# A change to a kernel

A Trainium2 kernel in raw Bass. Each change is traced through the code before it is run; then its result is given, and at the end why.

## The inputs

From the reference program:

~~~python
D_MODEL = 1024
BATCH = 1
SEQ = 256
DEPTH = 1
DEC_BATCH = 1
DEC_SEQ = 1024
PAST_LEN = 128
N_ATT_HEADS = 16
N_KV_GROUPS = 4
ATT_HEAD_DIM = D_MODEL // N_ATT_HEADS
ATT_WIDTH = N_ATT_HEADS * ATT_HEAD_DIM
KV_WIDTH = N_KV_GROUPS * ATT_HEAD_DIM
WINDOW = 128
BLOCK = 128
N_MLSTM_HEADS = 4
MLSTM_WIDTH = D_MODEL
MLSTM_HEAD_DIM = MLSTM_WIDTH // N_MLSTM_HEADS
CHUNK = 128
FORGET_BIAS = 3.0
D_FF = 2816
CONV_WIDTH = 3
EPS = 1e-6
SPLIT_SIZES = (ATT_WIDTH, KV_WIDTH, KV_WIDTH,
               MLSTM_WIDTH, MLSTM_WIDTH, MLSTM_WIDTH, MLSTM_WIDTH,
               2 * N_MLSTM_HEADS, 2 * N_MLSTM_HEADS, 2 * D_MODEL)
IN_WIDTH = int(sum(SPLIT_SIZES))
SPLIT_POINTS = tuple(int(c) for c in np.cumsum(SPLIT_SIZES)[:-1])
kernel_name = "hybrid_bidir_mlstm_swa_encoder"
F32 = jnp.float32
_drawn_inputs = setup_inputs
def setup_inputs(seed: int = 0) -> dict:
    key = jax.random.key(seed)
    ks = jax.random.split(key, 20)
    nrm = lambda k, shape, s: jax.random.normal(k, shape, F32) * s
    gain = lambda k, n: 1.0 + nrm(k, (DEPTH, n), 0.05)
    return {
        "x_prompt": nrm(ks[0], (BATCH, SEQ, D_MODEL), 1.0),
        "x_sample": nrm(ks[1], (DEC_BATCH, DEC_SEQ, D_MODEL), 1.0),
        "pre_mix_norm": gain(ks[2], D_MODEL),
        "w_in": nrm(ks[3], (DEPTH, D_MODEL, IN_WIDTH), D_MODEL ** -0.5),
        "b_in": nrm(ks[4], (DEPTH, IN_WIDTH), 0.02),
        "attn_sink": nrm(ks[5], (DEPTH, N_ATT_HEADS), 0.5),
        "mlstm_norm": gain(ks[6], MLSTM_WIDTH),
        "w_att_branch": nrm(ks[7], (DEPTH, ATT_WIDTH, D_MODEL), ATT_WIDTH ** -0.5),
        "w_mlstm_branch": nrm(ks[8], (DEPTH, MLSTM_WIDTH, D_MODEL), MLSTM_WIDTH ** -0.5),
        "w_out": nrm(ks[9], (DEPTH, D_MODEL, D_MODEL), D_MODEL ** -0.5),
        "post_mix_norm": gain(ks[10], D_MODEL),
        "pre_ffn_norm": gain(ks[11], D_MODEL),
        "w_ffn_up": nrm(ks[12], (DEPTH, D_MODEL, 2 * D_FF), D_MODEL ** -0.5),
        "ffn_conv_w": nrm(ks[13], (DEPTH, CONV_WIDTH, D_FF), CONV_WIDTH ** -0.5),
        "ffn_conv_b": nrm(ks[14], (DEPTH, D_FF), 0.02),
        "w_ffn_down": nrm(ks[15], (DEPTH, D_FF, D_MODEL), D_FF ** -0.5),
        "post_ffn_norm": gain(ks[16], D_MODEL),
    }
def setup_inputs(seed=0):
    import zlib
    import numpy as np
    out = dict(_drawn_inputs(seed))
    spreads = {}
    factors = {'attn_sink': 7.523, 'ffn_conv_b': 4.97}
    for name, (base, spread) in spreads.items():
        noise = np.random.default_rng([zlib.crc32(name.encode()), seed]).standard_normal(out[name].shape)
        drawn = base * np.exp(spread * noise) if base else spread * noise
        out[name] = __import__('jax').numpy.asarray(drawn.astype(out[name].dtype))
    for name, factor in factors.items():
        out[name] = (out[name] * factor).astype(out[name].dtype)
    return out
~~~

## The kernel

This version passes the check below. Parts that the changes do not touch are left out, as marked.

~~~python
import numpy as np
import concourse.bass as bass
from concourse import mybir
F32 = mybir.dt.float32
F32R = mybir.dt.float32r
ALU = mybir.AluOpType
ACT = mybir.ActivationFunctionType
AX = mybir.AxisListType
P = 128
D = 1024
KT = D // P
SEQ_A, SEQ_B = 256, 1024
T = SEQ_A + SEQ_B
NB = T // P
NB_A = SEQ_A // P
HEADS = 4
DH = 256
HD = 64
# ... lines 19 to 24 left out
WIN = HALF + 2
BIG = 1e30
C_MQ, C_MK, C_AQ, C_AKV, C_G, C_IF = 0, 8, 16, 24, 28, 44
C_PRE, C_MLN, C_POSTMIX, C_PREFFN, C_POSTFFN = 45, 53, 61, 69, 77
C_CW, C_CB = 85, 85 + 3 * FT
NCOL = C_CB + FT
M_UNITS, A_UNITS = 8, 7
U_B = 1 + HEADS * (M_UNITS + A_UNITS)
W_MB, W_OUT = U_B, U_B + 2 * KT
W_UP = W_OUT + KT
W_DOWN = W_UP + 2 * FT
B_MB, B_AB, B_OUT = 0, KT, (2 * KT, 3 * KT)
B_UP = (4 * KT, 7 * KT + 2 * FT)
# ... lines 38 to 43 stand in the diff
M_BESIDE = [[2 * j + 4, 2 * j + 5] for j in range(NB - 2)] + [[20], [21]]
TURN_BANK = [6, 7, 5]
CHUNKS = [(0, 512), (512, 1024), (1024, T)]
WCH = [(0, 322), (322, WIN)]
OCH = [(0, HALF // 2), (HALF // 2, HALF)]
ACH = [(0, 432), (432, 864), (864, T)]
POOL_ADDS = (1, 3, 5)
FZ = 14
def m_unit(h, k):
    return 1 + (M_UNITS + A_UNITS) * h + k
def a_unit(h, k):
    return 1 + (M_UNITS + A_UNITS) * h + M_UNITS + k
def dram_unit(p):
# ... lines 57 to 62 left out
    last = [("if", 0, 2)]
# ... lines 64 to 75 left out
    last = {}
# ... lines 77 to 81 left out
        last[bank] = (eng, count[eng])
    return out, count
GROUPS, GROUP_COUNT = group_tables()
def lin(f, h):
    if isinstance(h, int):
        return f(h)
    a, b = f(0), f(1)
    assert f(2) == 2 * b - a
    return h * (b - a) + a if b != a else a
def build(nc, w, xt, cols, bvo, sink, outs):
    zo = nc.dram_tensor("zo_scratch", (HEADS, NB, P, DH), F32).ap()
# ... lines 93 to 102 left out
    def at(name, off, shape, dt=F32):
        return nc.alloc_sbuf_tensor_at(name, shape, dt, offset=base + off)
# ... lines 105 to 114 left out
    v_tok = at("v_tok", 143360, [P, NB, DH + 1])
    h_acc = at("h_acc", 153664, [P, NB, DH])
    c_st = at("c_st", 163904, [P, 2, 2, DH + 1])
# ... lines 118 to 126 left out
    ident = at("ident", 188512, [P, P])
    mask = at("mask", 189024, [P, 2, P])
    absrel = at("absrel", 190048, [P, 3 * P])
    tokcol = at("tokcol", 191584, [P, 4, 2 * HEADS * NB])
    decay = at("decay", 193376, [P, 2 * HEADS * NB])
    slope8 = at("slope8", 193792, [P, 16])
    sinks = at("sinks", 193856, [P, 16])
    bias_vo = at("bias_vo", 194240, [P, 2 * DH])
    ex = [at("ex_0", 196288, [P, 2, P]), at("ex_1", 187488, [P, 2, P])]
    qw = at("qw", 197312, [P, 2, 2, P])
    wk = at("wk", 199392, [P, 2, DH])
    v_hl = [at("v_hl_a", 196288, [P, 6, 2, HD], F32R), at("v_hl_b", 207584, [P, NB - 6, 2, HD], F32R)]
    kk_h = at("kk_h", 183392, [P, T], F32R)
    kk_l = at("kk_l", 178272, [P, T], F32R)
# ... lines 141 to 147 stand in the diff
    HC_AQ, HC_AKV, HC_G, HC_MLN, HC_MQ, HC_MK = 20, 22, 23, 27, 30, 32
    colt = at("colt", 212096, [P, NCOL + 2])
    eps_col = colt[:, NCOL:NCOL + 1]
    one_col = colt[:, NCOL + 1:NCOL + 2]
    xs = at("xs", 122880, [P, KT, T])
    sq0 = at("sq0", 168032, [P, 2, T])
    rs0 = at("rs0", 178272, [P, T])
    ones0 = at("ones0", 196288, [P, P])
    r_if = at("r_if", 203008, [P, T])
    r_li = at("r_li", 158784, [P, T])
    r_f = at("r_f", 163904, [P, T])
    r_b = at("r_b", 169024, [P, T])
    r_m = at("r_m", 174144, [P, T])
# ... lines 161 to 163 left out
    r80 = at("r80", 184512, [P, 4, P])
# ... lines 165 to 192 left out
    ps = nc.alloc_psum_tensor("ps", [P, 8, 512], F32)
    def sem(name):
        return nc.alloc_semaphore(name)
# ... lines 196 to 202 left out
    s_cstp = sem("consts_pool")
# ... lines 204 to 223 left out
    p_exp = sem("rows80_exp")
    p_w = sem("inter_rows_stored")
    p_col = sem("cols_transposed")
    p_tc = sem("tokcol_ready")
    m_sel = sem("m_head_columns")
    a_sel = sem("a_next_head_columns")
    m_bw = [sem("m_rows_landed0"), sem("m_rows_landed1")]
    m_um = sem("m_rows_masked")
    m_x = sem("m_exp")
    m_sc = sem("m_scores_and_keys_turned")
    m_ev = sem("m_scores_and_keys_kept")
    m_a = sem("m_weights")
    m_q = sem("m_query_scaled")
    m_wk = sem("m_wk")
    m_nd = sem("m_numden")
# ... lines 239 to 245 stand in the diff
    m_y = sem("m_y_transposed")
    s_ym = sem("ym_stored")
    m_ye = sem("m_y_evacuated")
    a_avt = sem("a_v_transposed")
    a_av = sem("a_v_tokens")
    a_kh = sem("a_keys_hi")
    a_kl = sem("a_keys_lo")
    a_qh = sem("a_query_hi")
    a_ql = sem("a_query_lo")
    a_s_done = sem("a_scores")
    a_m = sem("a_max")
    a_x = sem("a_exp")
    a_p = sem("a_probs")
# ... lines 259 to 319 left out
    def v_block(blk):
        return v_hl[0][:, blk] if blk < 6 else v_hl[1][:, blk - 6]
    def tiles_before(j):
        return sum(len(kblocks(n)) for n in range(j))
    def chunk_of(d, i):
        return i if d == 0 else NB - 1 - i
    def fresh(d, i):
        c = chunk_of(d, i)
        lo, hi = seq_of(c)
        return c == (lo if d == 0 else hi - 1)
    def updates(d, i):
        return i + 1 < NB and not fresh(d, i + 1)
    def updates_to(d, i):
# ... lines 333 to 338 stand in the diff
    with ctx_block as block:
        @block.sync
        def _(sp):
            for c, (a, b) in enumerate(CHUNKS):
                sp.dma_start(xs[:, :, a:b], xt[:, :, a:b].rearrange("k p t -> p k t")).then_inc(s_xl[c], 16)
                if c == 0:
                    sp.dma_start(unit_raw[:, 0], w[0:1].rearrange("o p (k c) -> (o p) k c", c=P)
                                 ).then_inc(s_unit[0], 16)
            sp.dma_start(colt[:, 0:NCOL], cols[:]).then_inc(s_cols, 16)
            sp.dma_start(sinks[:], sink[0:1, :].to_broadcast([P, 16])).then_inc(s_cols, 16)
            def load(unit_of, h):
                n1 = unit_of(1 if not isinstance(h, int) else h)
                slot = n1 % SLOTS
                if n1 >= SLOTS:
                    sp.wait_ge(d_done, lin(lambda k: GROUPS[LAST_GROUP[unit_of(k) - SLOTS]][0] + 1, h))
                sp.dma_start(unit_raw[:, slot], w[bass.ds(lin(unit_of, h), 1)]
                             .rearrange("o p (k c) -> (o p) k c", c=P)).then_inc(s_unit[slot], 16)
            def store_gate(k, h):
                for c, (a, b) in enumerate(CHUNKS):
                    pos = k * 3 + c
                    sp.wait_ge(ev_act, lin(lambda hh: GROUPS[("A", hh, pos)][3], h))
                    sp.dma_start(gs[bass.ds(h * 4 + k, 1), :, a:b].rearrange("o p t -> (o p) t"),
                                 g_st[:, pos % 2, 0:b - a]).then_inc(s_gs[pos % 2], 16)
            def store_o(h):
                for blk in range(NB):
                    sp.wait_ge(ev_dve, lin(lambda k: GROUPS[("M", k, 12 + blk)][3], h))
                    sp.dma_start(zo[bass.ds(h, 1), blk].rearrange("o p t -> (o p) t"),
                                 o_st[:, blk % 2, :]).then_inc(s_os[blk % 2], 16)
            def m_loads(h, gates_h):
                for k in range(M_UNITS):
# ... lines 369 to 371 left out
                    if k == 3:
                        if gates_h is not None:
                            sp.wait_ge(ev_dve, lin(lambda hh: NB * (hh + 1), gates_h))
                        sp.dma_start(bias_vo[:], bvo[bass.ds(h + 1, 1), :].to_broadcast([P, 2 * DH])
# ... lines 376 to 386 left out
            sp.dma_start(bias_vo[:], bvo[0:1, :].to_broadcast([P, 2 * DH])).then_inc(s_bvo, 16)
# ... lines 388 to 402 left out
            sp.dma_start(r80[0:2 * HEADS * NB], by_chunk[2:6].rearrange("q r t -> r q t")).then_inc(p_80, 16)
# ... lines 404 to 410 left out
            def load_b(p, i=None, step=0):
                src = w[dram_unit(p):dram_unit(p) + 1] if i is None else w[bass.ds(i * step + dram_unit(p), 1)]
# ... lines 413 to 463 left out
            with sp.Fori(0, KT // 2) as i:
                for g in range(6):
                    s, (a, b) = g // 3, ACH[g % 3]
                    sp.wait_ge(b_mix, i * 6 + (3 * KT + g - 1))
                    for n, src in enumerate((gs[bass.ds(i * 4 + s, 1), :, a:b], mb_d[bass.ds(i * 2 + s, 1), :, a:b])):
# ... lines 469 to 522 left out
        def _(pool):
            nc.gpsimd.memset(ident[:], 0.0)
            nc.gpsimd.memset(mask[:], 0.0)
            nc.gpsimd.memset(one_col, 1.0)
# ... lines 527 to 529 left out
            nc.gpsimd.affine_select(out=ident[:], in_=ident[:], compare_op=ALU.not_equal, fill=1.0, base=0,
# ... lines 531 to 533 left out
            nc.gpsimd.affine_select(out=mask[:, 1], in_=mask[:, 1], compare_op=ALU.is_ge, fill=-BIG, base=0,
                                    pattern=[[-1, P]], channel_multiplier=1).then_inc(s_cstp, 1)
            def split(slot, rslot):
                nc.gpsimd.tensor_tensor(ring_h[:, :, slot * P:(slot + 1) * P], raw[:, rslot],
                                        one_col.unsqueeze(2).to_broadcast([P, KT, P]), ALU.mult)
# ... lines 539 to 542 left out
            def take(unit_of, h):
                slot = unit_of(1 if not isinstance(h, int) else h) % SLOTS
                pool.wait_ge(s_unit[slot], lin(lambda k: 16 * (unit_of(k) // SLOTS + 1), h))
                nc.gpsimd.tensor_tensor(unit_h[:, slot], unit_raw[:, slot],
                                        one_col.unsqueeze(2).to_broadcast([P, KT, P]), ALU.mult)
# ... lines 548 to 562 left out
            def scale_queries(i, h):
                if i > 1:
                    pool.wait_ge(m_nd, lin(lambda k: NB * k + i, h))
                for d in range(2):
                    if not fresh(d, i):
                        c = chunk_of(d, i)
                        last = nc.gpsimd.tensor_tensor(qw[:, d], mq_t[:, :, c * P:(c + 1) * P],
                                                       bw[:, i % 2, d, 1].unsqueeze(1).to_broadcast([P, 2, P]),
                                                       ALU.mult)
                last.then_inc(m_q, 1)
            def scale_keys(i, h):
# ... lines 574 to 578 left out
                for d in range(2):
                    if updates(d, i):
                        c = chunk_of(d, i)
                        last = nc.gpsimd.tensor_tensor(wk[:, d].rearrange("p (e t) -> p e t", e=2),
                                                       mk_t[:, :, c * P:(c + 1) * P],
                                                       tcol(3, d, h, c).unsqueeze(2).to_broadcast([P, 2, P]),
                                                       ALU.mult)
# ... lines 586 to 645 left out
        def rstd_half(act, number, width, bank):
            act.wait_ge(n_sum, number)
            for c, (a, b) in enumerate(WCH if width == WIN else OCH):
                nc.scalar.activation(rs[:, a:b], ps[:, bank + c, 0:b - a], ACT.Ln, bias=eps_col, scale=1.0 / D)
            act.drain()
            nc.scalar.activation(rs[:, 0:width], rs[:, 0:width], ACT.Exp, scale=-0.5).then_inc(n_rs, 1)
        def halves_act(act):
            act.wait_ge(b_done, 3 * KT)
            for k in range(KT):
                act.wait_ge(s_yar[k], 16)
                nc.scalar.activation(yh[:, k], ya_raw[:, YA_AT[k]], ACT.Identity).then_inc(b_hi, 1)
            with act.Fori(0, KT // 2) as i:
                for g in range(6):
# ... lines 659 to 661 left out
                    nc.scalar.activation(ga, ga, ACT.Tanh, scale=0.5).then_inc(b_ga, 1)
# ... lines 663 to 678 left out
            def h2_hi(g, k):
                act.wait_ge(n_h2, k + 1) if g == 0 else act.wait_ge(s_h2r, 16)
                nc.scalar.activation(h2_h[:, k], h2_raw[:, k], ACT.Identity).then_inc(n_hh, 1)
# ... lines 682 to 759 left out
        def _(act):
# ... lines 761 to 770 left out
            for c, (a, b) in enumerate(CHUNKS):
                act.wait_ge(s_sqm, (c + 1) * KT)
                nc.scalar.activation(rs0[:, a:b], ps[:, 2 + c, 0:b - a], ACT.Ln, bias=eps_col, scale=1.0 / D)
                act.drain()
                nc.scalar.activation(rs0[:, a:b], rs0[:, a:b], ACT.Exp, scale=-0.5).then_inc(s_rs, 1)
                for k in range(KT):
# ... lines 777 to 779 left out
                    nc.scalar.activation(ht_h[:, k, a:b], xs[:, k, a:b], ACT.Identity).then_inc(s_xh, 1)
            def evac(key_of, h, dst, bias, scale=1.0, func=ACT.Identity, rows=slice(0, P)):
# ... lines 782 to 785 left out
                return nc.scalar.activation(dst, src, func, bias=bias, scale=scale)
            for c, (a, b) in enumerate(CHUNKS):
                evac(lambda k, c=c: ("if", 0, c), 0, r_if[:, a:b], colt[:, C_IF:C_IF + 1]).then_inc(ev_act, 1)
            def evac_m(g, h, shift=0):
                a, b = CHUNKS[g % 3]
                u = g // 3
                dst = (mq_t if u < 2 else mk_t)[:, u % 2, a:b]
                col = (HC_MQ if u < 2 else HC_MK) + u % 2
                if g == 0:
                    act.wait_ge(a_sel, lin(lambda k: k + shift + 1, h))
                evac(lambda k: ("M", k + shift, g), h, dst, hc[:, col:col + 1],
                     1.0 if u < 2 else DH ** -0.5).then_inc(ev_act, 1)
            act.drain()
            for g in range(3):
                evac_m(g, 0)
            act.wait_ge(p_abs, 1)
# ... lines 802 to 816 stand in the diff
                    act.dma_start(bw[:, i % 2, d], rows_d[0:2, bass.ds(h + (4 * d + shift), 1), c * P:(c + 1) * P]
                                  .rearrange("q o t -> o q t").to_broadcast([P, 2, P])).then_inc(m_bw[i % 2], 16)
            act.wait_ge(p_w, 16)
            act.wait_ge(p_col, 1)
            for i in range(2):
                load_rows(i, 0)
            def evac_a(g, h):
                a, b = CHUNKS[g % 3]
                u = g // 3
                if u < 4:
                    if g >= 2:
                        act.wait_ge(s_gs[g % 2], lin(lambda k: 16 * (6 * k + g // 2), h))
                    evac(lambda k: ("A", k, g), h, g_st[:, g % 2, 0:b - a],
# ... lines 830 to 840 left out
                         rows=slice(HD, P)).then_inc(ev_act, 1)
            def exponents(i, h):
                act.wait_ge(m_um, lin(lambda k: NB * k + i + 1, h))
                if i >= 2:
                    act.wait_ge(m_nd, lin(lambda k: NB * k + i - 1, h))
                for d in range(2):
                    last = nc.scalar.activation(ex[i % 2][:, side(d, i)], bw[:, i % 2, d, 0], ACT.Exp,
                                                bias=tcol(0, d, h, chunk_of(d, i)))
                last.then_inc(m_x, 1)
            def keep_scores(i, h):
                act.wait_ge(m_sc, lin(lambda k: NB // 2 * k + i + 1, h))
                nc.scalar.activation(s_sv[:, i], ps[:, 2, 0:2 * P].rearrange("p (c t) -> p c t", c=2), ACT.Copy)
                nc.scalar.activation(mk_t.rearrange("p e (c t) -> p c e t", t=P)[:, i:NB - i:NB - 1 - 2 * i],
# ... lines 854 to 863 stand in the diff
                keep_scores(0, h)
                evac_a(0, h)
# ... lines 866 to 871 stand in the diff
                    if i + 2 < NB:
# ... lines 873 to 886 stand in the diff
                    evac_m(0, h, 1)
                split_keys(h)
# ... lines 889 to 901 stand in the diff
                act.drain()
                nc.scalar.activation(small[:, 10:12], small[:, 8:10], ACT.Exp, scale=-0.5)
                act.drain()
                for d in range(2):
                    c = chunk_of(d, i)
                    last = nc.scalar.activation(h_acc[:, c], h_acc[:, c], ACT.Copy, scale=small[:, 10 + d:11 + d])
                last.then_inc(m_yn, 1)
            def finish_y(i, h):
                act.wait_ge(m_y, lin(lambda k: 5 * k + i - 4, h))
                if i > 5:
                    act.wait_ge(s_ym, lin(lambda k: 32 * (5 * k + i - 5), h))
                for dt in range(2):
                    last = nc.scalar.activation(y_st[:, dt], ps[:, 7, 256 * dt:256 * dt + 256]
                                                .rearrange("p (c t) -> p c t", c=2), ACT.Copy,
                                                scale=hc[:, HC_MLN + dt:HC_MLN + dt + 1])
                last.then_inc(m_ye, 1)
                act.wait_ge(m_ye, lin(lambda k: 5 * k + i - 4, h))
                for d in range(2):
                    c = chunk_of(d, i)
                    act.dma_start(ym_d.rearrange("(h e p) t -> h p e t", e=2, p=P)
                                  [bass.ds(h, 1), :, :, c * P:(c + 1) * P].rearrange("o p e t -> (o p) e t"),
                                  y_st[:, :, d, :]).then_inc(s_ym, 16)
            def exps(j, h):
# ... lines 925 to 927 left out
                for r in range(QPG):
                    nc.scalar.activation(prob[:, r, a:b], prob[:, r, a:b], ACT.Exp, bias=small[:, 20 + r:21 + r],
                                         scale=HD ** -0.5, accum_out=small[:, 24 + r:25 + r])
                nc.scalar.activation(small[:, 32:36], small[:, 28:32], ACT.Exp).then_inc(a_x, 1)
            def evac_pt(j, h):
                act.wait_ge(a_t, lin(lambda k: NB * k + j + 1, h))
                for n in range(len(kblocks(j))):
                    nc.scalar.activation(prob_h[:, n], ps[:, TURN_BANK[n], :], ACT.Identity).then_inc(a_pt, 1)
            def split_keys(h):
                act.drain()
                act.wait_ge(a_avt, lin(lambda k: k + 1, h))
                nc.scalar.activation(kk_h[:], kk_t[:], ACT.Identity).then_inc(a_kh, 1)
            def split_query(j, h):
# ... lines 941 to 944 left out
                for odd in range(2):
                    rows = slice(HD * odd, HD * odd + HD)
                    last = nc.scalar.activation(q_st[j > 0][rows, odd], aq_t[rows, :, j * P:(j + 1) * P], ACT.Identity)
# ... lines 948 to 954 left out
            def store_o(j, h):
                act.wait_ge(a_o, lin(lambda k: NB * k + j + 1, h))
                act.dma_start(ya_d.rearrange("(h r p) t -> h p r t", r=QPG, p=HD)
                              [bass.ds(h, 1), :, :, j * P:(j + 1) * P].rearrange("o p r t -> (o p) r t"),
                              ya_st[:]).then_inc(s_ya, 16)
            def gate_tanh(n):
                a, b = CHUNKS[n % 3]
                act.wait_ge(s_gw[n % 3], 16 * (n // 3 + 1))
                nc.scalar.activation(gw[:, a:b], gw[:, a:b], ACT.Tanh, scale=0.5).then_inc(b_gt, 1)
            def ym_hi(*tiles):
                for k in tiles:
                    act.wait_ge(s_ymr[k], 16)
                    nc.scalar.activation(yh[:, k], ym_raw[:, k], ACT.Identity).then_inc(b_hi, 1)
            def attend(h, dense):
                if dense:
                    evac_m(1, h, 1)
                split_query(1, h)
                if dense:
                    evac_m(M_FIRST[0], h, 1)
                exps(0, h)
                if dense:
                    for g in M_FIRST[1:]:
                        evac_m(g, h, 1)
# ... lines 978 to 980 left out
                for j in range(NB):
# ... lines 982 to 992 left out
                    for g in M_BESIDE[j]:
                        if dense and g < 12:
                            evac_m(g, h, 1)
# ... lines 996 to 1019 left out
        def _(dve):
            V = nc.vector
            V.memset(ones0[:], 1.0)
            V.memset(eps_col, EPS).then_inc(s_cst, 1)
            for r in range(16):
                V.memset(slope8[:, r:r + 1], -(2.0 ** (-8.0 * (r + 1) / 16)) * HD ** 0.5)
            dve.wait_ge(s_cstp, 1)
            V.scalar_tensor_tensor(absrel[:], absrel[:], -1.0, absrel[:], ALU.mult, ALU.max)
            dve.drain()
            V.tensor_scalar(g_st[:, 0, 0:3 * P], absrel[:], float(P), BIG, ALU.is_gt, ALU.mult)
# ... lines 1030 to 1032 left out
            V.tensor_scalar(colt[:, C_MK:C_MK + 8], colt[:, C_MK:C_MK + 8], DH ** -0.5, None, ALU.mult)
# ... lines 1034 to 1036 left out
            for c, (a, b) in enumerate(CHUNKS):
                dve.wait_ge(s_rs, c + 1)
                for k in range(KT + 1):
                    if k < KT:
                        V.scalar_tensor_tensor(xs[:, k, a:b], xs[:, k, a:b], colt[:, C_PRE + k:C_PRE + k + 1],
                                               rs0[:, a:b], ALU.mult, ALU.mult).then_inc(s_xn, 1)
# ... lines 1043 to 1048 left out
            V.memset(v_tok[:, :, DH:DH + 1], 1.0)
# ... lines 1050 to 1061 left out
            V.scalar_tensor_tensor(r_b[0:36], r_f[0:36], -1.0, r_f[0:36], ALU.mult, ALU.max).then_inc(p_abs, 1)
# ... lines 1063 to 1065 left out
            V.tensor_tensor_scan(r_b[0:4], r_rst[0:4], r_f[0:4], 0.0, ALU.mult, ALU.add)
            V.tensor_tensor_scan(r_b[32:36][:, ::-1], r_rst[32:36][:, ::-1], r_f[32:36][:, ::-1], 0.0,
                                 ALU.mult, ALU.add)
# ... lines 1069 to 1081 left out
            ulast = small[:, 40:50]
# ... lines 1083 to 1090 left out
                            r_li[0:36].rearrange("p (c t) -> p c t", t=P),
                            ulast[0:36].unsqueeze(2).to_broadcast([36, NB, P]), ALU.add)
            V.tensor_scalar(r_m[0:36], r_m[0:36], -1.0, None, ALU.mult).then_inc(p_args, 1)
            def evac_vo(blk, h, shift=0):
                dve.wait_ge(d_done, lin(lambda k: GROUPS[("M", k + shift, 12 + blk)][0] + 1, h))
                if blk == 0:
                    dve.wait_ge(s_bvo, lin(lambda k: 16 * (k + shift + 1), h))
                if blk >= 2:
                    dve.wait_ge(s_os[blk % 2], lin(lambda k: 16 * (5 * (k + shift) + blk // 2), h))
                elif shift:
                    dve.wait_ge(s_os[blk % 2], lin(lambda k: 16 * 5 * (k + shift), h))
                bank = (12 + blk) % 2
                V.tensor_tensor(v_tok[:, blk, 0:DH], ps[:, bank, 0:DH], bias_vo[:, 0:DH], ALU.add)
# ... lines 1104 to 1112 stand in the diff
                dve.wait_ge(m_x, lin(lambda k: NB * k + i + 1, h))
                kept = s_sv[:, min(i, NB - 1 - i)]
                V.tensor_tensor(ex[i % 2][:], ex[i % 2][:], kept, ALU.mult).then_inc(m_a, 1)
            def state(d, i, h):
                if not updates(d, i):
                    return
                dve.wait_ge(m_cu[d], lin(lambda k: 8 * k + updates_to(d, i), h))
                src = ps[:, 5:7, 0:DH + 1]
                if fresh(d, i):
                    last = V.tensor_copy(c_st[:, d], src)
                else:
                    last = V.scalar_tensor_tensor(
                        c_st[:, d], c_st[:, d], decay[:, bass.ds(h * NB + (d * HEADS * NB + chunk_of(d, i)), 1)], src,
                        ALU.mult, ALU.add)
                last.then_inc(m_c[d], 1)
            def normalise_h(i, h):
                ch = [chunk_of(d, i) for d in range(2)]
                dve.wait_ge(m_nd, lin(lambda k: NB * k + i + 1, h))
                V.scalar_tensor_tensor(small[:, 4:6], ps[:, 3:5, DH], -1.0, hc[:, 2 * i:2 * i + 2], ALU.mult, ALU.max)
                dve.drain()
                V.tensor_tensor(small[:, 0:2], ps[:, 3:5, DH], small[:, 4:6], ALU.max)
                dve.drain()
                V.reciprocal(small[:, 2:4], small[:, 0:2])
                dve.drain()
                for d in range(2):
                    if i < 5:
                        last = V.tensor_scalar(h_acc[:, ch[d]], ps[:, 3 + d, 0:DH], small[:, 2 + d:3 + d], None,
                                               ALU.mult)
                    else:
# ... lines 1142 to 1157 stand in the diff
                dve.drain()
                V.tensor_copy(hc[:, 0:2 * NB:2], tokcol[:, 2, bass.ds(h * NB, NB)])
                V.tensor_copy(hc[:, 1:2 * NB:2][:, ::-1], tokcol[:, 2, bass.ds(h * NB + HEADS * NB, NB)])
                V.tensor_copy(hc[:, HC_AQ:HC_AQ + 2], colt[:, bass.ds(h * 2 + C_AQ, 2)])
                V.tensor_copy(hc[:, HC_AKV:HC_AKV + 1], colt[:, bass.ds(h + C_AKV, 1)])
                V.tensor_copy(hc[:, HC_G:HC_G + 4], colt[:, bass.ds(h * 4 + C_G, 4)])
                V.tensor_copy(hc[:, HC_MLN:HC_MLN + 2], colt[:, bass.ds(h * 2 + C_MLN, 2)]).then_inc(m_sel, 1)
                if dense:
                    next_columns(h + 1)
                weights(0, h)
# ... lines 1168 to 1178 stand in the diff
                dve.wait_ge(a_s_done, lin(lambda k: NB * k + j + 1, h))
                flat = ps[:, 2:5, :].rearrange("p b t -> p (b t)")
                if j > 0:
                    dve.wait_ge(a_t, lin(lambda k: NB * k + j, h))
                for r in range(QPG):
                    V.scalar_tensor_tensor(prob[:, r, a:b], absrel[:, a:b], slope8[:, bass.ds(h * QPG + r, 1)],
                                           flat[:, S_AT[r] + a:S_AT[r] + b], ALU.mult, ALU.add)
                dve.drain()
                V.tensor_reduce(small[:, 16:20], prob[:, :, a:b], AX.X, ALU.max)
            def exp_bias(j, h):
                dve.drain()
                V.scalar_tensor_tensor(small[:, 16:20], sinks[:, bass.ds(h * QPG, QPG)], HD ** 0.5, small[:, 16:20],
                                       ALU.mult, ALU.max)
                dve.drain()
                V.tensor_scalar(small[:, 20:24], small[:, 16:20], -(HD ** -0.5), None, ALU.mult)
                dve.drain()
                V.tensor_tensor(small[:, 28:32], sinks[:, bass.ds(h * QPG, QPG)], small[:, 20:24],
                                ALU.add).then_inc(a_m, 1)
            def normalise(j, h):
# ... lines 1198 to 1200 left out
                V.tensor_tensor(small[:, 36:40], small[:, 32:36], small[:, 24:28], ALU.add)
                dve.drain()
                V.reciprocal(small[:, 36:40], small[:, 36:40])
                dve.drain()
                for r in range(QPG):
                    last = V.tensor_scalar(prob[:, r, a:b], prob[:, r, a:b], small[:, 36 + r:37 + r], None, ALU.mult)
                last.then_inc(a_p, 1)
            def next_columns(h):
                V.tensor_copy(hc[:, HC_MQ:HC_MQ + 2], colt[:, bass.ds(h * 2 + C_MQ, 2)])
                V.tensor_copy(hc[:, HC_MK:HC_MK + 2], colt[:, bass.ds(h * 2 + C_MK, 2)]).then_inc(a_sel, 1)
            def gate_product(n):
# ... lines 1212 to 1214 left out
                V.scalar_tensor_tensor(gw[:, a:b], gw[:, a:b], 1.0, ps[:, n % 2, 0:b - a], ALU.add, ALU.mult
                                       ).then_inc(b_mix, 1)
            def split_values(h):
                dve.wait_ge(a_avt, lin(lambda k: k + 1, h))
                for n, blocks in enumerate((6, NB - 6)):
                    src = ps[:, 5 + n, 0:blocks * HD].rearrange("p (c e) -> p c e", c=blocks)
                    V.tensor_scalar(v_hl[n][:, :, 0], src, 1.0, None, ALU.mult)
                    dve.drain()
                    last = V.tensor_tensor(v_hl[n][:, :, 1], src, v_hl[n][:, :, 0].bitcast(F32), ALU.subtract)
                last.then_inc(a_av, 1)
            def split_query(j, h):
                dve.wait_ge(a_qh, lin(lambda k: NB * k + j + 1, h))
                for odd in range(2):
                    rows, other = slice(HD * odd, HD * odd + HD), slice(HD - HD * odd, P - HD * odd)
                    last = V.tensor_tensor(q_st[j > 0][other, odd], aq_t[rows, :, j * P:(j + 1) * P],
                                           q_st[j > 0][rows, odd].bitcast(F32), ALU.subtract)
                last.then_inc(a_ql, 1)
            def split_probs(j, h):
# ... lines 1233 to 1235 left out
                for n in range(len(kblocks(j))):
                    dve.wait_ge(a_pt, lin(lambda k: tiles_before(NB) * k + tiles_before(j) + n + 1, h))
                    last = V.tensor_tensor(prob_l[:, n], ps[:, TURN_BANK[n], :], prob_h[:, n].bitcast(F32),
# ... lines 1239 to 1244 left out
            def attend(h, dense):
# ... lines 1246 to 1255 left out
                for j in range(NB):
# ... lines 1257 to 1263 left out
                    for blk in vo[:1]:
                        evac_vo(blk, h, 1)
# ... lines 1266 to 1272 left out
                    for blk in vo[1:]:
                        evac_vo(blk, h, 1)
# ... lines 1275 to 1292 left out
            with dve.Fori(0, KT // 2) as i:
                for g in range(6):
# ... lines 1295 to 1299 left out
                    V.scalar_tensor_tensor(ga, ga, 1.0, ps[:, g, 0:b - a], ALU.add, ALU.mult)
# ... lines 1301 to 1303 left out
                    hi = mg_h[:, bass.ds(i * 2 + s, 1), a:b].rearrange("p o t -> p (o t)")
                    lo = mg_l[:, bass.ds(i * 2 + s, 1), a:b].rearrange("p o t -> p (o t)")
                    V.tensor_scalar(hi, ga, 0.5, None, ALU.mult)
                    dve.drain()
                    V.scalar_tensor_tensor(lo, ga, 0.5, hi.bitcast(F32), ALU.mult, ALU.subtract)
# ... lines 1309 to 1324 left out
            def residual(g, k):
                V.scalar_tensor_tensor(x1[g][:, k], x1[g][:, k], colt[:, C_POSTMIX + k:C_POSTMIX + k + 1], rs[:],
                                       ALU.mult, ALU.mult)
                dve.drain()
                V.tensor_tensor(x1[g][:, k], x1[g][:, k], xr[g][:, k], ALU.add).then_inc(n_x1, 1)
            def h2_value(g, k):
                V.scalar_tensor_tensor(xr[g][:, k], x1[g][:, k], colt[:, C_PREFFN + k:C_PREFFN + k + 1], rs[:],
                                       ALU.mult, ALU.mult).then_inc(n_h2, 1)
# ... lines 1333 to 1350 left out
            def up_tile(half, i, s, f_hi, f_lo):
# ... lines 1352 to 1358 left out
                else:
                    col = lambda n: colt[:, bass.ds(i * 2 + (C_CW + n * FT + s), 1)]
                for a, b, o in segments:
                    V.tensor_scalar(cv[:, a:b], a_s[:, o + 1:o + 1 + b - a], col(1), col(3), ALU.mult, ALU.add)
                dve.drain()
                for a, b, o in segments:
                    V.scalar_tensor_tensor(cv[:, a:b], a_s[:, o:o + b - a], col(0), cv[:, a:b], ALU.mult, ALU.add)
                dve.drain()
                for a, b, o in segments:
                    last = V.scalar_tensor_tensor(cv[:, a:b], a_s[:, o + 2:o + 2 + b - a], col(2), cv[:, a:b],
                                                  ALU.mult, ALU.add)
# ... lines 1370 to 1372 left out
                for c, (a, b) in enumerate(OCH):
                    V.tensor_tensor(fs[:, a:b], fs[:, a:b], ps[:, 4 * s + 2 + c, 0:b - a], ALU.mult)
                dve.drain()
                V.tensor_scalar(f_hi, fs[:], 1.0, None, ALU.mult)
                dve.drain()
                V.tensor_tensor(f_lo, fs[:], f_hi.bitcast(F32), ALU.subtract).then_inc(c_fl, 1)
            def final(half, k):
                V.scalar_tensor_tensor(yo[half][:, k], yo[half][:, k], colt[:, C_POSTFFN + k:C_POSTFFN + k + 1],
                                       rs[:, 0:HALF], ALU.mult, ALU.mult)
                dve.drain()
                V.tensor_tensor(yo[half][:, k], yo[half][:, k], xo[half][:, k], ALU.add).then_inc(e_y, 1)
            for half in range(2):
# ... lines 1385 to 1425 left out
                with dve.Fori(FZ // 2, FT // 2) as i:
                    for s in range(2):
                        f_hi, f_lo = [f_x[:, bass.ds(i * 2 + (s - FZ), 1), part, :].rearrange("p o t -> p (o t)")
# ... lines 1429 to 1437 left out
            for k in range(KT):
                if k in POOL_ADDS:
                    V.scalar_tensor_tensor(yo[1][:, k], yo[1][:, k], colt[:, C_POSTFFN + k:C_POSTFFN + k + 1],
                                           rs[:, 0:HALF], ALU.mult, ALU.mult).then_inc(e_yn, 1)
# ... lines 1442 to 1444 left out
        def _(pe):
# ... lines 1446 to 1448 left out
            def dense(out_ap, slot, rhs, kts=KT, k_first=0, first=True, last=True, before=None):
                hi, lo = rhs
                for k in range(kts):
# ... lines 1452 to 1460 left out
                    ins = mm(out_ap, wl, hi(k + k_first), start=False, stop=last and k == kts - 1)
                return ins
# ... lines 1463 to 1479 left out
            def vo_group(blk, h, shift=0):
                g = 12 + blk
                if blk == 0:
                    pe.wait_ge(s_split, lin(lambda k: m_unit(k + shift, 7) + 1, h))
                bank_free(pe, lambda k: ("M", k + shift, g), h)
                t = slice(blk * P, (blk + 1) * P)
                for k in range(KT):
                    mm(ps[:, g % 2, :], ht_h[:, k, t], unit_h[:, 0:4, k], start=k == 0, stop=False)
                    mm(ps[:, g % 2, :], ht_h[:, k, t], unit_l[:, 0:4, k], start=False, stop=False)
                    ins = mm(ps[:, g % 2, :], ht_l[:, k, t], unit_h[:, 0:4, k], start=False, stop=k == KT - 1)
                ins.then_inc(d_done, 1)
            def m_dense(g, h, shift=0):
                if g < 12:
                    unit_group("M", g // 3, g % 3, h, shift)
                else:
                    vo_group(g - 12, h, shift)
            sum_squares(0)
            for c, (a, b) in enumerate(CHUNKS):
                if c + 1 < len(CHUNKS):
                    sum_squares(c + 1)
                if c == 0:
                    pe.wait_ge(s_split, 1)
                if c == 2:
                    pe.wait_ge(ev_act, 1)
                def ht_tile(k):
                    pe.wait_ge((s_htd, s_htp)[k % 2], c * KT // 2 + k // 2 + 1)
# ... lines 1506 to 1517 stand in the diff
                    pe.wait_ge(ev_act, lin(lambda k: GROUPS[("M", k, 11)][3], h))
                else:
                    pe.wait_ge(m_ev, lin(lambda k: NB // 2 * k + i, h))
                for n, c in enumerate((i, NB - 1 - i)):
                    t = slice(c * P, (c + 1) * P)
                    for dt in range(2):
                        nc.tensor.transpose(ps[:, 7, 256 * n + P * dt:256 * n + P * dt + P], mk_t[:, dt, t], ident[:])
                    for dt in range(2):
                        ins = mm(ps[:, 2, P * n:P * n + P], mk_t[:, dt, t], mq_t[:, dt, t], start=dt == 0, stop=dt == 1)
                ins.then_inc(m_sc, 1)
            def m_numden(i, h):
                if i == 0:
                    pe.wait_ge(ev_dve, lin(lambda k: GROUPS[("M", k, 21)][3], h))
# ... lines 1531 to 1533 left out
                for d in range(2):
                    if not fresh(d, i):
                        pe.wait_ge(m_c[d], lin(lambda k: 8 * k + updates_to(d, i - 1), h))
                        for dt in range(2):
                            mm(ps[:, 3 + d, 0:DH + 1], qw[:, d, dt], c_st[:, d, dt], start=dt == 0, stop=False)
                pe.wait_ge(m_a, lin(lambda k: NB * k + i + 1, h))
                for d in range(2):
                    ins = mm(ps[:, 3 + d, 0:DH + 1], ex[i % 2][:, side(d, i)], v_tok[:, chunk_of(d, i)],
                             start=fresh(d, i), stop=True)
                ins.then_inc(m_nd, 1)
            def m_update(d, i, h):
# ... lines 1545 to 1552 left out
                for dt in range(2):
                    ins = mm(ps[:, 5 + dt, 0:DH + 1], wk[:, d, dt * P:(dt + 1) * P], v_tok[:, chunk_of(d, i)],
                             start=True, stop=True)
                ins.then_inc(m_cu[d], 1)
            def m_turn(i, h):
                pe.wait_ge(m_yn, lin(lambda k: 5 * k + i - 4, h))
                if i > 5:
                    pe.wait_ge(m_ye, lin(lambda k: 5 * k + i - 5, h))
                for d in range(2):
                    for dt in range(2):
                        ins = nc.tensor.transpose(ps[:, 7, 256 * dt + P * d:256 * dt + P * d + P],
                                                  h_acc[:, chunk_of(d, i), dt * P:(dt + 1) * P], ident[:])
                ins.then_inc(m_y, 1)
            def turn_values(h):
                for c in range(NB):
                    bank, at_c = (5, c) if c < 6 else (6, c - 6)
                    ins = nc.tensor.transpose(ps[:, bank, at_c * HD:(at_c + 1) * HD],
                                              av_t[HD:P, c * P:(c + 1) * P], ident[HD:P, HD:P])
                ins.then_inc(a_avt, 1)
# ... lines 1572 to 1598 left out
            def a_scores(j, h):
# ... lines 1600 to 1606 left out
                for r in range(QPG):
                    lo = S_AT[r] + a
                    while lo < S_AT[r] + b:
                        hi = min(S_AT[r] + b, (lo // 512 + 1) * 512)
                        k0 = (j - 1) * P + lo - S_AT[r]
                        for n, keys in enumerate((kk_h, kk_l)):
                            ins = mm(ps[:, 2 + lo // 512, lo % 512:lo % 512 + hi - lo], q_st[j > 0][:, r % 2, r // 2],
                                     keys[:, k0:k0 + hi - lo], start=n == 0, stop=n == 1)
                        lo = hi
                ins.then_inc(a_s_done, 1)
            def a_turn(j, h):
# ... lines 1618 to 1621 left out
                for n, blk in enumerate(kb):
                    o = (blk - j + 1) * P
# ... lines 1624 to 1627 left out
                    for r in range(QPG):
                        ins = nc.tensor.transpose(ps[:, TURN_BANK[n], r * P:(r + 1) * P], prob[:, r, o:o + P], ident[:])
                ins.then_inc(a_t, 1)
                if len(kb) < 3 and j + 1 < NB:
                    a_scores(j + 1, h)
            def a_values(j, h):
# ... lines 1634 to 1637 left out
                for n, blk in enumerate(kb):
                    vals = v_block(blk).rearrange("p s e -> p (s e)")
                    mm(ps[:, 5, :], vals, prob_h[:, n], start=n == 0, stop=False)
                    ins = mm(ps[:, 5, :], vals, prob_l[:, n], start=False, stop=n == len(kb) - 1)
                ins.then_inc(a_v, 1)
# ... lines 1643 to 1693 left out
            def two_chunks(bank0, slot, hi, lo, chunks, **kw):
                for c, (a, b) in enumerate(chunks):
                    ins = dense(ps[:, bank0 + c, 0:b - a], slot, (lambda k: hi(k)[:, a:b], lambda k: lo(k)[:, a:b]),
                                **kw)
                return ins
            def feature_sum(st, m, bank):
                pe.wait_ge(q_acc[st], 14 * (m + 1))
                for c, (a, b) in enumerate(WCH if st_width(st, m) == WIN else OCH):
                    ins = mm(ps[:, bank + c, 0:b - a], ones[:], acc[st][:, a:b], start=True, stop=True)
                ins.then_inc(n_sum, 1)
# ... lines 1704 to 1770 left out
def pack_units(w_in, w_att, w_mlstm, w_out, w_up, w_down):
# ... lines 1772 to 1782 left out
    for h in range(HEADS):
        c = h * DH
# ... lines 1785 to 1802 left out
def pack_cols(b_in, pre, mln, postmix, preffn, postffn, conv_w, conv_b):
# ... lines 1804 to 1814 left out
    for h in range(HEADS):
        for o in (off_g, off_g + D):
            col += [b_in[o + h * DH:o + h * DH + P], b_in[o + h * DH + P:o + (h + 1) * DH]]
# ... lines 1818 to 1824 left out
def kernel(x_prompt, x_sample, pre_mix_norm, w_in, b_in, attn_sink, mlstm_norm, w_att_branch, w_mlstm_branch,
# ... lines 1826 to 1834 left out
    bv, bo = bi[0, off_mv:off_mv + D].reshape(HEADS, DH), bi[0, off_mv + D:off_mv + 2 * D].reshape(HEADS, DH)
# ... lines 1836 to 1851 left out
~~~

## The check

Each version is built for the chip and then run in the instruction-level simulator with its race detector on. The run must end, and the outputs must be finite and agree with the reference within bounds. A version can fail by a data race, a semaphore race, a deadlock, NaN or inf, wrong values, a read of memory that it has not written, or a refusal by the build. The simulator fills memory that was never written with NaN and refuses most reads of bytes that still belong to an earlier tile.

## Change 1, to the kernel above

~~~diff
--- before.py
+++ after.py
@@ -38,6 +38,7 @@
 B_DOWN = (B_UP[0] + 2 * FT, B_UP[1] + 2 * FT)
 B_END = B_DOWN[1] + 3 * KT
 S_AT = [3 * P * r for r in range(4)]
+COLS_AT = 5
 A_TAKE = [0, 1, 3, 4, 6]
 A_STEP = [[1]] + [[2 * i, 2 * i + 1] for i in range(1, 8)] + [[16], [17]]
 M_FIRST = [2, 3]
@@ -141,7 +142,7 @@
     q_st = [at("q_st_first", 205536, [P, 2, 2, P], F32R), at("q_st", 209632, [P, 2, 2, P], F32R)]
     g_st = at("g_st", 201440, [P, 2, 512])
     o_st = at("o_st", 205536, [P, 2, DH])
-    o_ld = at("o_ld", 207584, [P, 2, DH])
+    o_ld = [at("o_ld_even", 205536, [P, 2, DH]), at("o_ld_odd", 207584, [P, 2, DH])]
     y_st = at("y_st", 209632, [P, 2, 2, P])
     small = at("small", 211680, [P, 64])
     hc = at("hc", 211936, [P, 40])
@@ -239,7 +240,7 @@
     m_h = sem("m_numden_read")
     m_cu = [sem("m_update_fwd"), sem("m_update_bwd")]
     m_c = [sem("m_state_fwd"), sem("m_state_bwd")]
-    m_ol = sem("m_o_loaded")
+    m_ol = [sem("m_o_loaded_even"), sem("m_o_loaded_odd")]
     m_ze = sem("m_o_exp")
     m_ss = sem("m_gated")
     m_yn = sem("m_normed")
@@ -333,6 +334,8 @@
         return sum(updates(d, n) for n in range(i + 1))
     def side(d, i):
         return int(chunk_of(d, i) >= NB // 2)
+    def o_loads(i, h):
+        return (3 * h + (i - 5) // 2 + 1) if i % 2 else (2 * h + (i - 6) // 2 + 1)
     def tcol(q, d, h, c):
         return tokcol[:, q, bass.ds(h * NB + (d * HEADS * NB + c), 1)]
     ctx_block = nc.Block()
@@ -802,15 +805,13 @@
             nc.scalar.activation(r_b[0:36], r_b[0:36], ACT.Exp, scale=-1.0)
             act.drain()
             nc.scalar.activation(r_b[0:36], r_b[0:36], ACT.Ln, bias=1.0).then_inc(p_ln, 1)
-            for g in range(3, 9):
+            for g in range(3, 12):
                 evac_m(g, 0)
             act.wait_ge(p_80, 32)
             nc.scalar.activation(r80[0:80, 1:4], r80[0:80, 1:4], ACT.Exp)
             nc.scalar.activation(decay[:], decay[:], ACT.Exp).then_inc(p_exp, 1)
             act.wait_ge(p_exp, 1)
             act.dma_start(rows_d[1].rearrange("r (c t) -> (r c) t", t=P), r80[0:80, 1]).then_inc(p_w, 16)
-            for g in range(9, 12):
-                evac_m(g, 0)
             def load_rows(i, h, shift=0):
                 for d in range(2):
                     c = chunk_of(d, i)
@@ -854,10 +855,11 @@
                                      ps[:, 7, :].rearrange("p (c e t) -> p c e t", c=2, e=2),
                                      ACT.Copy).then_inc(m_ev, 1)
             def output_gate(i, h):
-                act.wait_ge(m_ol, lin(lambda k: 32 * (5 * k + i - 4), h))
-                nc.scalar.activation(o_ld[:], o_ld[:], ACT.Exp, scale=-1.0)
+                o = o_ld[i % 2]
+                act.wait_ge(m_ol[i % 2], lin(lambda k: 32 * o_loads(i, k), h))
+                nc.scalar.activation(o[:], o[:], ACT.Exp, scale=-1.0)
                 act.drain()
-                nc.scalar.activation(o_ld[:], o_ld[:], ACT.Identity, bias=one_col).then_inc(m_ze, 1)
+                nc.scalar.activation(o[:], o[:], ACT.Identity, bias=one_col).then_inc(m_ze, 1)
             def mlstm(h, dense):
                 act.wait_ge(m_sel, lin(lambda k: k + 1, h))
                 exponents(0, h)
@@ -866,6 +868,8 @@
                 for i in range(NB):
                     if i + 1 < NB:
                         exponents(i + 1, h)
+                    if 5 <= i + 1 < NB:
+                        output_gate(i + 1, h)
                     if i > 5:
                         finish_y(i - 1, h)
                     evac_a(A_STEP[i][0], h)
@@ -873,14 +877,12 @@
                         load_rows(i + 2, h)
                     if i + 1 < NB // 2:
                         keep_scores(i + 1, h)
-                    if i >= 5:
-                        output_gate(i, h)
                     for g in A_STEP[i][1:]:
                         evac_a(g, h)
                     if i >= 5:
                         rstd(i, h)
-                    if i >= 4 and i < NB - 1:
-                        load_o(i + 1, h)
+                    if 3 <= i < NB - 2:
+                        load_o(i + 2, h)
                 for g in range(18, 21):
                     evac_a(g, h)
                 if dense:
@@ -889,13 +891,13 @@
                 split_query(0, h)
                 finish_y(NB - 1, h)
             def load_o(i, h):
-                if i > 5:
-                    act.wait_ge(m_yn, lin(lambda k: 5 * k + i - 5, h))
+                if i > 6:
+                    act.wait_ge(m_ss, lin(lambda k: 5 * k + i - 6, h))
                 for s in range(2):
                     act.wait_ge(s_os[s], lin(lambda k: 16 * 5 * (k + 1), h))
                 for d in range(2):
-                    act.dma_start(o_ld[:, d, :], zo[bass.ds(h, 1), chunk_of(d, i)]
-                                  .rearrange("o p t -> (o p) t")).then_inc(m_ol, 16)
+                    act.dma_start(o_ld[i % 2][:, d, :], zo[bass.ds(h, 1), chunk_of(d, i)]
+                                  .rearrange("o p t -> (o p) t")).then_inc(m_ol[i % 2], 16)
             def rstd(i, h):
                 act.wait_ge(m_ss, lin(lambda k: 5 * k + i - 4, h))
                 nc.scalar.activation(small[:, 8:10], small[:, 6:8], ACT.Ln, bias=eps_col, scale=1.0 / DH)
@@ -1104,9 +1106,10 @@
                 V.tensor_tensor(o_st[:, blk % 2], ps[:, bank, DH:2 * DH], bias_vo[:, DH:2 * DH],
                                 ALU.add).then_inc(ev_dve, 1)
             for blk in range(NB):
+                if blk == COLS_AT:
+                    dve.wait_ge(p_col, 1)
+                    V.tensor_copy(tokcol[:], ps[:, 2, 0:320].rearrange("p (q r) -> p q r", q=4)).then_inc(p_tc, 1)
                 evac_vo(blk, 0)
-            dve.wait_ge(p_col, 1)
-            V.tensor_copy(tokcol[:], ps[:, 2, 0:320].rearrange("p (q r) -> p q r", q=4)).then_inc(p_tc, 1)
             def weights(i, h):
                 if i < NB // 2:
                     dve.wait_ge(m_ev, lin(lambda k: NB // 2 * k + i + 1, h))
@@ -1142,16 +1145,18 @@
                         last = V.scalar_tensor_tensor(h_acc[:, ch[d]], ps[:, 3 + d, 0:DH], small[:, 2 + d:3 + d],
                                                       h_acc[:, ch[d]], ALU.mult, ALU.add)
                 last.then_inc(m_h, 1)
+            def gate_ahead(i, h):
+                dve.wait_ge(m_ze, lin(lambda k: 5 * k + i - 4, h))
+                V.reciprocal(o_ld[i % 2][:], o_ld[i % 2][:])
             def gated(i, h):
                 ch = [chunk_of(d, i) for d in range(2)]
-                dve.wait_ge(m_ze, lin(lambda k: 5 * k + i - 4, h))
-                V.reciprocal(o_ld[:], o_ld[:])
+                o = o_ld[i % 2]
                 dve.drain()
                 for d in range(2):
-                    V.tensor_tensor(h_acc[:, ch[d]], h_acc[:, ch[d]], o_ld[:, d], ALU.mult)
+                    V.tensor_tensor(h_acc[:, ch[d]], h_acc[:, ch[d]], o[:, d], ALU.mult)
                 dve.drain()
                 for d in range(2):
-                    last = V.scalar_tensor_tensor(o_ld[:, d], h_acc[:, ch[d]], 1.0, h_acc[:, ch[d]],
+                    last = V.scalar_tensor_tensor(o[:, d], h_acc[:, ch[d]], 1.0, h_acc[:, ch[d]],
                                                   ALU.mult, ALU.mult, accum_out=small[:, 6 + d:7 + d])
                 last.then_inc(m_ss, 1)
             def mlstm(h, dense):
@@ -1168,11 +1173,13 @@
                 for i in range(NB):
                     normalise_h(i, h)
                     state(0, i, h)
+                    if i + 1 < NB:
+                        weights(i + 1, h)
                     if i >= 5:
                         gated(i, h)
+                    if 5 <= i + 1 < NB:
+                        gate_ahead(i + 1, h)
                     state(1, i, h)
-                    if i + 1 < NB:
-                        weights(i + 1, h)
             def scores_max(j, h):
                 kb = kblocks(j)
                 a, b = (kb[0] - j + 1) * P, (kb[-1] - j + 2) * P
@@ -1506,12 +1513,13 @@
                 dense(ps[:, c % 2, 0:b - a], in_unit(0), (lambda k: ht_h[:, k, a:b], lambda k: ht_l[:, k, a:b]),
                       before=ht_tile).then_inc(d_done, 1)
             for g in range(22):
+                if g == 12 + COLS_AT:
+                    pe.wait_ge(p_exp, 1)
+                    pe.wait_ge(s_cstp, 1)
+                    for q in range(4):
+                        ins = nc.tensor.transpose(ps[:, 2, 80 * q:80 * q + 80], r80[0:80, q], ident[0:80, 0:80])
+                    ins.then_inc(p_col, 1)
                 m_dense(g, 0)
-            pe.wait_ge(p_exp, 1)
-            pe.wait_ge(s_cstp, 1)
-            for q in range(4):
-                ins = nc.tensor.transpose(ps[:, 2, 80 * q:80 * q + 80], r80[0:80, q], ident[0:80, 0:80])
-            ins.then_inc(p_col, 1)
             pe.wait_ge(p_tc, 1)
             def m_scores(i, h):
                 if i == 0:
~~~

### Trace

1. The hunks, in order.
- `COLS_AT = 5` is new.
- `o_ld` becomes two tiles, even at 205536 and odd at 207584, 2048 bytes each.
- `m_ol` becomes two semaphores, and `o_loads` gives their counts.
- ACT prologue: groups 9-11 are evacuated before `act.wait_ge(p_80, 32)`.
- ACT loop: `output_gate(i + 1)` runs in trip i, before `rstd(i, h)`. `load_o(i + 2)` runs in trips 3-7 and waits on `m_ss` instead of `m_yn`.
- DVE prologue: the `tokcol` copy from bank 2 comes before block 5.
- DVE loop: `weights(i + 1)` precedes `gated(i)`, and the `m_ze` wait and reciprocal move to `gate_ahead(i + 1)`, one trip early.
- PE prologue: the `r80` transposes into bank 2 come before group 17.

2. Does the prologue deadlock? PE at g = 17 waits `p_exp`, which needs ACT past group 11 and `p_80`. Before the change ACT waited for `p_80` ahead of group 9. PE could not refill the two alternating banks past that point, so `p_80` cannot depend on the value groups. DVE blocks 0-4 need only groups 12-16 and the stores of blocks 0-2. DVE then waits `p_col`, which PE gives after group 16. No cycle.

3. Bank 2 is written by the transposes, read by the DVE copy under `p_col`, and next written by `m_scores` after `pe.wait_ge(p_tc, 1)`. Its earlier reader, the first `rs0` Ln call, precedes the normalised inputs of the dense groups. `r80` is transposed after `p_exp`. `tokcol` ends at 191584 + 5120 = 196704 if four rows of 80 fp32 were 5120 bytes. That is miscounted.

4. Correction: 4 * 80 * 4 = 1280 bytes, so `tokcol` ends at 192864, below `decay`. The copied shape [P, 4, 80] matches 320 columns. `evac_m(9..11)` fills `mk_t[:, 1]`; the placement of `mk_t` is left out, but groups 6-8 already wrote its other half ahead of the same wait.

5. Does the even tile collide with `o_st` and `q_st_first`, both at 205536? `load_o` waits `s_os[s]` at 80(k+1) for both slots, so all ten stores of this head have left `o_st`. Those stores follow the DVE writes over the old query tile. The later `split_query(0, h)` on ACT follows `rstd(9)`, whose `m_ss` wait at 5k+5 covers `gated(8)`, the last even use. The odd tile shares 207584 with `v_hl_b`. Its first load in trip 3 follows `exponents(4)`, which waits `m_nd` at 10k+3. PE matmuls complete in order, so the previous head's value matmuls are over.

6. Load counts. Odd i = 5, 7, 9 gives 3h+1, 3h+2, 3h+3. Even i = 6, 8 gives 2h+1, 2h+2. Each load is two DMAs of 16, so a wait for 32 times the count is the full total. Load 7 is issued in trip 5, after `output_gate(5)` consumed load 5 in trip 4. Load 8 (trip 6) follows gate 6 (trip 5), and load 9 (trip 7) follows gate 7 (trip 6). No semaphore has two loads in flight. Reuse: load 7 waits `m_ss` 5k+1, load 8 waits 5k+2 and load 9 waits 5k+3, which are `gated(5)`, `gated(6)` and `gated(7)`, the right tile each time.

7. Gate order. `gate_ahead(5)` in DVE trip 4 waits `m_ze` 5k+1. ACT trip 4 reaches it after `exponents(5)`, which needs only `m_um` and `m_nd` 10k+4. `gated(5)` then drains before reading the reciprocal. No cycle appears.

8. Does moving `weights` uncover a write? `m_a(i+1)` no longer implies that `state(1, i)` is done. `m_numden(i+1)` waits `m_c[d]` itself when it is not fresh, and when it is fresh `updates(1, i)` is false. The matmul order then protects banks 5 and 6 for `m_update(0, i+1)`. Banks 3 and 4 are read by `normalise_h(i)`, ahead of `weights(i+1)` on DVE. `ex[(i+1) % 2]` is protected by `m_x`. Covered.

9. What did the old `m_ze` wait also order? `rstd(i)` reads `small[:, 6:8]` on ACT: `nc.scalar.activation(small[:, 10:12]...` follows the Ln from `small[:, 6:8]`. `gated(i+1)` on DVE rewrites those columns through `accum_out=small[:, 6 + d:7 + d]`. Formerly `gated(i+1)` waited `m_ze(i+1)`, and `output_gate(i+1)` stood after `rstd(i)` on ACT. Now `output_gate(i+1)` stands before `rstd(i)`, so that edge is gone.

10. Middle trip, i = 5. Before `gated(6)` DVE runs `weights(7)`, which waits `m_x` 10k+8. `exponents(7)` opens ACT trip 6, after `rstd(5)` and its drains. The edge is restored for every `gated(i+1)` with i+2 < 10, that is up to `gated(8)`.

11. Last trip. Before `gated(9)` there is no `weights(10)`. DVE's waits are `m_ze` 5k+5, from ACT trip 8 before `rstd(8)`, `m_cu[1]` 8k+8 in `state(1, 8)`, and `m_nd` 10k+10. `m_numden(9)` waits `m_a(9)`, posted in DVE trip 8 before `gated(8)`, and `m_c`. `m_a(9)` rests on `exponents(9)`, again before `rstd(8)`. ScalarE and VectorE run unsynchronised except through semaphores, as the Trainium skill's "Trainium Architecture — The Big Picture" states. So nothing printed orders the Ln read in `rstd(8)` before the accumulator write in `gated(9)`. ACT has `finish_y(7)` and `evac_a(16)` to pass before that read.

12. One unseen edge could close it: `m_turn(8)` waits `m_yn`, which follows `rstd(8)`. If PE issues `m_turn(8)` before `m_numden(9)`, `m_nd` carries the order. The PE loop is left out. A `m_numden` issued ahead of the previous turn fits the purpose of posting `m_a` early, but that is not proof. The dense groups do not help: group 17 reuses the bank of group 15, evacuated in ACT trip 7.

13. Weighing. Tiles, load counts and prologue close. The exposed access is `small[:, 6:8]` between `rstd(8)` and `gated(9)`, in every head, certain unless the unseen PE order supplies an edge. The forecast is a data race there, with a pass as the alternative.

Verdict before the run: it fails with a data race (chance of passing: 40 in 100).

### Result

The version failed with a data race.

~~~text
RaceCondition: Single-core race (core 0)
WRITE(small_94) without proper synchronization with prior op READ(small_94) which is Activation instruction #186, but this WRITE is only synchronized with Activation instructions through #180.
Prior Instruction I-2153 : ACT Activation wait:S[m_gated]>=4 out=[dt.float32@small_94_set+8:[[64, 128], [1, 2]]] in=[dt.float32@small_94_set+6:[[64, 128], [1, 2]], dt.float32@colt_96_set+173:[[175, 128], [1, 1]], 0.00390625, 0] func=ActivationFunctionType.Ln 
Current Instruction I-4930 : DVE TensorScalarPtr out=[dt.float32@o_ld_odd_92_set:[[512, 128], [1, 256]], dt.float32@small_94_set+6:[[64, 128], [1, 1]]] in=[dt.float32@h_acc_60_set+2304:[[2560, 128], [1, 256]], 1, dt.float32@h_acc_60_set+2304:[[2560, 128], [1, 256]]] op0=AluOpType.mult reverse0=False op1=AluOpType.mult reverse1=False apply_transpose=False is_tensor_scalar_addr=False is_scalar_tensor_tensor=True is_tensor_tensor_scan=False negate_second_output=False 
~~~

## Trying a fix

Step 11 found it: the Activation read waiting `m_gated` at 4 is the Ln of `rstd(8)` in head 0, and the DVE write at `small` column 6 into `o_ld_odd` is `gated(9)`. The write needs a wait on the previous `m_yn`.

~~~diff
--- before.py
+++ after.py
@@ -1152,4 +1152,6 @@
                 ch = [chunk_of(d, i) for d in range(2)]
                 o = o_ld[i % 2]
+                if i > 5:
+                    dve.wait_ge(m_yn, lin(lambda k: 5 * k + i - 5, h))
                 dve.drain()
                 for d in range(2):
~~~

For `gated(9)` the count is 5k+4, posted by `rstd(8)` after its Ln, so the read precedes the write. The next `m_yn` increment needs `m_ss` from `gated(9)`, so the count cannot race. In middle trips `weights(i + 1)` already implies the order. The risk is a cycle through the left-out PE loop in the last trip, though no printed wait makes `rstd(8)` depend on `gated(9)`. A second, hidden fault is possible. A pass is likely. Chance of passing: 86 in 100.

The patched version passed the check.

The pass confirms that `rstd(8)` and `gated(9)` are now ordered and that the added wait closes no cycle through the left-out PE loop; the patched version was not run on a chip. It cures the fault. In trips 6 to 8 the wait repeats an order already held. In the last trip `gated(9)` gives up overlapping the rest of `rstd(8)`, whose `h_acc` scaling must also end. The moved gates stay.

## Why change 1 failed

A scratch column may be rewritten only after its reader on the other engine is known to be done, and a semaphore shows this only if its increment follows that read. In the earlier passing kernel `gated(9)` waited `m_ze`, posted by `output_gate(9)` in ACT trip 9, after the read; that protected the columns.

A chip is exposed too, since its engines run in parallel: if DVE gets ahead, `rstd(8)` normalises with the sum of `gated(9)`.

The trace in hindsight. The forecast was right. Steps 9 to 11 decided it: the `m_ze` edge lost, `m_x` restoring it up to `gated(8)`, and nothing for `gated(9)`. Step 3 is false in "ends at 191584 + 5120 = 196704": four rows of 80 fp32 take 4 * 80 * 4 = 1280 bytes, giving 192864, as step 4 already corrected. Step 12 left an edge through the PE loop open; the result settles that no order there covers the pair. Step 2's claim that "`p_80` cannot depend on the value groups" was an inference over left-out lines; the patched version, which keeps that prologue, passes the simulator. Step 2 is also false in "need only": block 0 waits `s_bvo` too, for the bias load that SP issues, which the change did not touch. No run showed a second fault.

To carry over. When a step that posts a semaphore is moved earlier on its engine, list every other access that its semaphore ordered, such as a small scratch column read between the old and new positions. Trace the last trip separately, where a later call that restored the order may not exist.
